# A change to a kernel

A Trainium2 kernel in raw Bass. Each change is traced through the code before it is run; then its result is given, and at the end why.

## The inputs

From the reference program:

~~~python
D_MODEL = 1024
BATCH = 1
SEQ = 256
DEPTH = 2
GRID_W = 64
CTX_LEN = 256
N_MOD = 9
D_FF = 2816
RMS_EPS = 1e-6
NEG_INF = -1e30
ROPE_THETA = 10000.0
N_MIX_GROUPS = 4
GROUP_W = D_MODEL // N_MIX_GROUPS
MIX_W = N_MIX_GROUPS * GROUP_W
MLA_HEADS = 4
MLA_NOPE = 64
MLA_ROPE = 32
MLA_V = GROUP_W // MLA_HEADS
MLA_Q_LORA = 256
MLA_KV_LORA = 128
MLA_QBLK = 128
NAT_HEADS = 4
NAT_HD = GROUP_W // NAT_HEADS
NAT_KR = 8
NAT_KC = 16
GDN_HEADS = 4
GDN_DK = 64
GDN_DV = GROUP_W // GDN_HEADS
GDN_CHUNK = 64
SSM_HEADS = 4
SSM_P = GROUP_W // SSM_HEADS
SSM_GROUPS = 2
SSM_STATE = 128
SSM_CHUNK = 128
CONV_K = 5
MLA_COLS = MLA_Q_LORA + MLA_KV_LORA + MLA_ROPE
NAT_COLS = 3 * GROUP_W
GDN_QK = GDN_HEADS * GDN_DK
GDN_QKV = 2 * GDN_QK + GDN_HEADS * GDN_DV
GDN_COLS = GDN_QKV + GROUP_W + 4 * GDN_HEADS
SSM_XBC = GROUP_W + 2 * SSM_GROUPS * SSM_STATE
SSM_COLS = GROUP_W + SSM_XBC + 2 * SSM_HEADS
IN_COLS = MLA_COLS + NAT_COLS + GDN_COLS + SSM_COLS
~~~

The reference program's inputs, by name, type and shape:

~~~text
x: float32 [1, 256, 1024]
c: float32 [1, 1024]
ctx: float32 [1, 256, 1024]
c_ctx: float32 [1024]
w_mod: float32 [2, 1024, 9216]
b_mod: float32 [2, 9216]
norm_g: float32 [2, 6, 1024]
ffn1_w1: float32 [2, 1024, 2816]
ffn1_w3: float32 [2, 1024, 2816]
ffn1_w2: float32 [2, 2816, 1024]
ffn2_w1: float32 [2, 1024, 2816]
ffn2_w3: float32 [2, 1024, 2816]
ffn2_w2: float32 [2, 2816, 1024]
w_in: float32 [2, 1024, 3256]
w_out: float32 [2, 1024, 1024]
mla_gq: float32 [2, 256]
mla_gkv: float32 [2, 128]
mla_wuq: float32 [2, 256, 384]
mla_wukv: float32 [2, 128, 512]
mla_gout: float32 [2, 256]
nat_rpb: float32 [2, 4, 15, 31]
nat_gout: float32 [2, 256]
gdn_conv_w: float32 [2, 5, 768]
gdn_a_log: float32 [2, 2, 4]
gdn_dt_bias: float32 [2, 2, 4]
gdn_gnorm: float32 [2, 64]
ssm_conv_w: float32 [2, 5, 768]
ssm_conv_b: float32 [2, 768]
ssm_a_log: float32 [2, 2, 4]
ssm_dt_bias: float32 [2, 2, 4]
ssm_d: float32 [2, 4]
ssm_gnorm: float32 [2, 256]
~~~

## The kernel

This version passes the check below. Parts that the changes do not touch are left out, as marked.

~~~python
from contextlib import ExitStack
import numpy as np
import concourse.bass as bass
from concourse import mybir
F32 = mybir.dt.float32
F32R = mybir.dt.float32r
ALU = mybir.AluOpType
ACT = mybir.ActivationFunctionType
AX = mybir.AxisListType.X
P = 128
RING = 4
SLOT = 8 * 272
# ... lines 13 to 23 left out
def constants(grid_w, window, theta, rope, lat):
# ... lines 25 to 40 left out
    first = np.clip(q - window // 2, 0, grid_w - window)
# ... lines 42 to 66 left out
def trunk(nc, out, consts, x, c, ctx, c_ctx, w_mod, b_mod, norm_g, ffn1_w1, ffn1_w3, ffn1_w2,
# ... lines 68 to 70 left out
    LAYERS, D, _ = w_in.shape
    KC = D // P
    FF = ffn1_w1.shape[2]
    FB = FF // P
    LAT, CTX = x.shape[1], ctx.shape[1]
    T = LAT + CTX
    HALF = CTX
    assert LAT == CTX == 256 and D == 1024 and FF == 2816
    NMOD = w_mod.shape[2] // D
# ... lines 80 to 82 left out
    MLA_SCALE, NAT_SCALE, GDN_SCALE = 96 ** -0.5, 64 ** -0.5, 64 ** -0.5
    PARTS = 2
    HB = FB // PARTS
    MOD_PIECES = NMOD * D // 256
    IN_PIECES = [[(1184, 256)], [(1440, 256)], [(1696, 256)], [(1952, 272)], [(2224, 256), (3248, 8)],
                 [(2480, 256)], [(2736, 256)], [(2992, 256)], [(0, 256)], [(256, 160)], [(416, 256)],
                 [(672, 256)], [(928, 256)]]
# ... lines 90 to 96 stand in the diff
    MOD_AFTER = {("up0", 0, 0): ("ffn0", 0), ("up1", 0, 0): ("ffn1", 0)}
    GAP_BEFORE = {("up0", 0, 0): ("start1", 0), ("in", 0): ("gap0", 0), ("up0", 0, 1): ("gap1", 0), ("up0", 1, 0): ("gap2", 0),
                  ("in", 1): ("gap0", 1), ("up0", 1, 1): ("gap1", 1)}
    for l in range(LAYERS):
        stages += [((name, l, 0), count, True) for name, count in FFN_PIECES]
        stages += [(("in", l), len(IN_PIECES), True), (("mix", l), MOD_PLAN["mix", l], False),
                   (("out", l), OUT_PIECES, True)]
        stages += [((name, l, 1), count, True) for name, count in FFN_PIECES]
    PIECES, SPLIT, SPLIT_PIECE = {}, [], []
    def next_piece(name, is_split):
        PIECES.setdefault(name, []).append(len(SPLIT))
        SPLIT.append(len(SPLIT_PIECE) if is_split else None)
        if is_split:
            SPLIT_PIECE.append(len(SPLIT) - 1)
# ... lines 111 to 117 stand in the diff
                    next_piece(GAP_BEFORE[name], False)
    MOD_FIRST, MOD_PIECE = {}, []
    for place, count in MOD_PLAN.items():
        MOD_FIRST[place] = len(MOD_PIECE)
        MOD_PIECE += PIECES.get(place, [None] * count)
# ... lines 123 to 131 stand in the diff
    for place, count in MOD_PLAN.items():
        if place[0] == "mix":
            in_attention, in_levels, in_scan, after_scan = MIX_PIECES[place[1]]
# ... lines 135 to 137 left out
        for part in parts:
# ... lines 139 to 143 left out
        return next((i, first, count) for i, (first, count) in enumerate(MOD_GROUPS) if first <= g < first + count)
    def ends_group(g):
        _, first, count = group_of(g)
        return g == first + count - 1
    es = ExitStack()
    with es:
        ARENA = 30336
        def sb(name, shape):
            return es.enter_context(nc.sbuf_tensor(name, shape, F32))
        arena_at = -(-nc.sbuf_base // 32) * 32
        arena = sb("arena", [P, ARENA])
        uT = sb("uT", [P, KC, T])
# ... lines 156 to 159 left out
        xT = sb("xT", [P, KC, T])
# ... lines 161 to 163 left out
        modT = sb("modT", [P, LAYERS, NMOD * KC, 2])
        gpre = sb("gpre", [P, 3, KC, 2])
# ... lines 166 to 174 left out
        ps = [es.enter_context(nc.psum_tensor(f"bank{b}", [P, 512], F32)) for b in range(8)]
        sems = {}
        def sem(name):
            if name not in sems:
                sems[name] = es.enter_context(nc.semaphore(name))
            return sems[name]
# ... lines 181 to 185 left out
        def view(at, *shape, parts=slice(0, P)):
            n = int(np.prod(shape))
            v = arena[parts, at:at + n]
            if len(shape) == 1:
                return v
            names = "abcd"[:len(shape)]
            return v.rearrange(f"p ({' '.join(names)}) -> p {' '.join(names)}",
                               **{k: s for k, s in zip(names, shape)})
        def rounded(name, at, *shape):
            return nc.alloc_sbuf_tensor_at(name, [P, *shape], F32R, offset=arena_at + 4 * at)
        uh, ul = rounded("uh", 0, KC, T), rounded("ul", 4096, KC, T)
        wh, wl = rounded("wh", 8192, 2, 2048), rounded("wl", 12288, 2, 2048)
# ... lines 198 to 200 left out
        sq = view(16384, KC, T)
        silu_t = view(27648, 2, T)
        sq_in, u_in = view(8192, KC, T), view(0, KC, T)
# ... lines 204 to 267 left out
        wl_out, wh_out = rounded("wl_out", 16384, 1, 2048), rounded("wh_out", 18432, 1, 2048)
        sc_s = uT[:, 4:6, :]
        xdt = uT[:, 6, :].rearrange("p (d n) -> p d n", d=2)
        xdc = uT[:, 7, :].rearrange("p (d n) -> p d n", d=2)
        fin_sq = view(20576, 2, NT, 256)
# ... lines 273 to 279 stand in the diff
        def column_of(g):
            l, p = divmod(g, MOD_PIECES)
            return l, START_COLUMN[g] if g < KC else p
        NORM_AT = (195, 195, 193, 194)
        SETUP_AFTER, X_BANKS = 9, (4, 2, 3, 5, 6, 7, 2, 3)
# ... lines 285 to 297 left out
            def link(ins):
                count[0] += 1
                ins.then_inc(s, 1)
                eng.wait_ge(s, count[0])
            return link
        pieces_done, mods_done = sem("pieces_done"), sem("mods_done")
        wh_ready, wl_ready = sem("wh_ready"), sem("wl_ready")
        uh_ready, ul_ready = sem("uh_ready"), sem("ul_ready")
        ul_pool, x_added = sem("ul_pool"), sem("x_added")
        post_ready, y_gained = sem("post_ready"), sem("y_gained")
        inverse_ready, inverse_spread = sem("inverse_ready"), sem("inverse_spread")
        hh_ready, hl_ready = sem("hh_ready"), sem("hl_ready")
        row_copied, row_turned, mod_copied = sem("row_copied"), sem("row_turned"), sem("mod_copied")
# ... lines 311 to 313 left out
        setup_t = sem("setup_t")
        mod_ready = sem("mod_ready")
        x_ready, x_squared, x_scaled = sem("x_ready"), sem("x_squared"), sem("x_scaled")
        u_dve, u_act = sem("u_dve"), sem("u_act")
        sums_ready, rms_ready = sem("sums_ready"), sem("rms_ready")
        w1_done, silu_done, gated = sem("w1_done"), sem("silu_done"), sem("gated")
# ... lines 320 to 340 left out
        def wait_unit(eng, l, n):
            if n in IN_LAST_UNIT:
                eng.wait_ge(pieces_done, SPLIT[PIECES["in", l][UNITS[n][1]]] + 1)
# ... lines 344 to 354 left out
        KK_BANKS, DECAY_BANKS, MLA_BANKS = ((0, 1), (5, 6)), (2, 7), (3, 4)
        QK_BANKS, VX_BANKS = (4, 7, 5, 6), (5, 6, 4, 7)
# ... lines 357 to 362 stand in the diff
        def first_of(l, dest):
            return first_out(l) if dest in QUERY else 0
# ... lines 365 to 371 left out
        POST_BANK, PRE_BANK = 5, 4
        def split_before(l, j):
            return KC * (4 * l + {0: 0, 1: 1, "out": 2, 2: 3}[j])
# ... lines 375 to 378 left out
        def pre_halves(l, j):
            return halves(l, j == 2)
# ... lines 381 to 386 left out
        def wait_x(eng, q, m):
            if m in POOL_ADDS:
                eng.wait_ge(x_added, len(POOL_ADDS) * q + POOL_ADDS.index(m) + 1)
            else:
                eng.wait_ge(x_ready, (KC - len(POOL_ADDS)) * q + m + 1 - sum(a < m for a in POOL_ADDS))
# ... lines 392 to 394 left out
        def gap_mods(l, j):
            place = (f"gap{j}", l)
# ... lines 397 to 436 left out
        block = es.enter_context(nc.Block())
        @block.sync
        def _(sp):
            def piece(n, srcs):
                if n >= RING:
                    before = SPLIT[n - RING]
                    if before is None:
                        sp.wait_ge(mods_done, MOD_PIECE.index(n - RING) + 1)
                    else:
                        sp.wait_ge(wl_ready, before + 1)
                for dst, src in srcs:
                    sp.dma_start(dst, src).then_inc(weights_landed[n % RING], 16)
# ... lines 449 to 460 left out
            def up_srcs(w1, w3, part):
                def srcs(p, n):
                    dst = ring[:, n % RING, 0:2048].rearrange("p (w k n) -> p w k n", w=2, k=KC)
                    return [(dst[:, i], w[:, :, p * P + part * HB * P:p * P + part * HB * P + P])
                            for i, w in enumerate((w1, w3))]
                return srcs
            def down_srcs(w2, part):
                def srcs(p, n):
                    dst = cols(n, HB, P)
# ... lines 470 to 477 stand in the diff
                    for h in (0, 4):
                        sp.dma_start(dst[:, h:h + 4, :], src[:, h:h + 4, :]).then_inc(sem(f"spare_landed{i}"), 16)
            def ffn(l, f, w1, w3, w2):
                for part in range(PARTS):
                    up, down = up_srcs(rows(w1[l]), rows(w3[l]), part), down_srcs(rows(w2[l]), part)
                    for j, n in enumerate(PIECES[f"up{part}", l, f]):
# ... lines 484 to 491 stand in the diff
                            params(j - 2)
                    for j, n in enumerate(PIECES[f"down{part}", l, f]):
                        piece(n, down(j, n))
            sp.dma_start(cst[:, 0:C_TRI], consts[:, 0:C_TRI]).then_inc(head_in, 16)
            sp.dma_start(cst[:, C_DIR:C_END], consts[:, C_DIR:C_END]).then_inc(head_in, 16)
            sp.dma_start(crow[0:8, :], c_ctx.rearrange("(k p) -> k p", p=P)).then_inc(head_in, 16)
            sp.dma_start(crow[8:16, :], c[0].rearrange("(k p) -> k p", p=P)).then_inc(head_in, 16)
            for t in range(NT):
                src = (ctx if t < 2 else x)[0, (t % 2) * P:(t % 2 + 1) * P, :]
                sp.dma_start(xin[:, t, :], src).then_inc(sem("x_in"), 16)
            mod_pieces(("start", 0))
            for l in range(LAYERS):
                a = prow[:, l, 0, :]
                for dst, src in ((a[0:72], b_mod[l].rearrange("(m p) -> m p", p=P)),
                                 (a[72:120], norm_g[l].rearrange("j (m p) -> (j m) p", p=P))):
                    sp.dma_start(dst, src).then_inc(sem("mod_params_in"), 16)
            def params(i):
                if i == 4:
                    sp.dma_start(cst[:, C_TRI:C_LEV], consts[:, C_TRI:C_LEV]).then_inc(params_in, 16)
                if i == 5:
                    sp.dma_start(cst[:, C_LEV:C_DIR], consts[:, C_LEV:C_DIR]).then_inc(params_in, 16)
# ... lines 513 to 533 left out
            for l in range(LAYERS):
# ... lines 535 to 552 left out
                sp.wait_ge(pieces_done, SPLIT[PIECES["in", l][-1]] + 1)
                with nc.allow_non_contiguous_dma(reason="Toeplitz expansion of the window bias"):
                    for t in range(2):
                        for rq in range(2):
                            for h in range(NH):
# ... lines 558 to 560 left out
                                sp.dma_start(dst, src).then_inc(nat_bias_in, 16)
# ... lines 562 to 567 left out
            sp.wait_ge(sem("out_copied"), 4)
            sp.dma_start(out.rearrange("b (t p) n -> p (b t) n", p=P), view(0, 2, D)).then_inc(sem("stored"), 16)
            sp.wait_ge(sem("stored"), 16)
        @block.tensor
        def _(pe):
            meet = meeting(pe)
            def landed(n):
                pe.wait_ge(weights_landed[n % RING], 32 * (n // RING + 1))
            def setup_x():
                pe.wait_ge(sem("x_in"), 16 * NT)
                for m in range(KC):
                    if m >= 6:
                        pe.wait_ge(sem("x_copied"), m - 4)
                    for t in range(NT):
                        last = pe.transpose(ps[X_BANKS[m]][:, t * P:(t + 1) * P],
                                            xin[:, t, m * P:(m + 1) * P], ident)
                    last.then_inc(setup_t, 1)
            def setup_params(r, bank):
                width = (120, 76)[r]
# ... lines 587 to 590 left out
            def mod_turn(g, bank):
                i, _, count = group_of(g)
                pe.wait_ge(row_copied, i + 1)
                columns = bank[:, 256:256 + 4 * count].rearrange("p (j b v) -> p j b v", b=2, v=2)
                for b in range(2):
                    turned = pe.matmul(columns[:, :, b, :], mod_row[:, b * P:(b + 1) * P],
                                       cst[:, C_SEL:C_SEL + 2 * count], start=True, stop=True)
                turned.then_inc(row_turned, 1)
            def mod_product(g, bank):
                _, first, count = group_of(g)
                n = MOD_PIECE[g]
                if n is None:
                    i = g - MOD_FIRST["spare", 0]
                    pe.wait_ge(sem(f"spare_landed{i}"), 32)
                    weights = spare[i]
                else:
                    landed(n)
                    weights = ring[:, n % RING, :]
                if g == first and first:
                    pe.wait_ge(mod_copied, first)
                for k in range(KC):
                    at = slice(32 * (k % 4), 32 * (k % 4) + 32)
                    own = 30 + 32 * k - 2 * (g - first)
                    product = pe.matmul(bank[at, 256:512], scT[:, own:own + 32], weights[:, k * 256:(k + 1) * 256],
                                        start=g == first and k < 4, stop=g == first + count - 1 and k >= 4)
                product.then_inc(mods_done, 1)
            def mod_group(g, bank):
                _, first, count = group_of(g)
                for i in range(first, first + count):
                    mod_product(i, bank)
                mod_turn(g, bank)
            def spread(n, bank, hs):
# ... lines 623 to 628 left out
                last.then_inc(inverse_spread, 1)
            def token_sums(bank, squares, hs, first, last):
                for i in tiles_of(hs):
                    done = pe.matmul(bank[32 * i:32 * i + 32, 0:P], ones[:, 0:32], squares[:, i * P:(i + 1) * P],
# ... lines 633 to 638 stand in the diff
                done.then_inc(sums_ready, 1)
            def prenorm(l, j, second=None, third=None):
                hs = pre_halves(l, j)
                for m in range(KC):
                    pe.wait_ge(x_squared, 8 * (3 * l + j) + m + 1)
                    done = token_sums(ps[PRE_BANK], squares_of(j)[:, m, :], hs, m == 0, m == KC - 1)
                    if m == 2 and second is not None:
                        mod_product(second, ps[GAP_BANK])
                done.then_inc(sums_ready, 1)
# ... lines 648 to 652 left out
            def postnorm(l, j, first):
# ... lines 654 to 660 left out
                token_sums(ps[POST_BANK], ysq_of(j), hs, False, True).then_inc(sums_ready, 1)
                spread(6 * l + 2 * j + 1, ps[POST_BANK], hs)
            def gap(l, j):
                first, second, third = gap_mods(l, j)
                postnorm(l, j, first)
                if after(l, j)[0] < LAYERS:
                    prenorm(*after(l, j), second, third)
            def split_product(bank, w_parts, x_parts, first, last):
                (w_hi, w_lo), (x_hi, x_lo) = w_parts, x_parts
# ... lines 670 to 689 stand in the diff
                y0 = y_before(l, 2 * f)
                for part in range(PARTS):
# ... lines 692 to 702 stand in the diff
                        for g, k in order:
                            if fresh and g == 0:
                                wait_low(pe, l, 2 * f, k)
                            ws = slice((g * KC + k) * P, (g * KC + k + 1) * P)
                            last = split_product(ps[2 * (j % 2) + g][:, t0:T], (wh[:, b, ws], wl[:, b, ws]),
                                                 (uh[:, k, t0:T], ul[:, k, t0:T]), k == 0, k == KC - 1)
                            if k == KC - 1:
                                last.then_inc((w1_done, pieces_done)[g], 1)
# ... lines 711 to 722 stand in the diff
                        pe.wait_ge(y_copied, y0 + KC * part + j - 1 + Y_CREDIT)
                        for k in range(HB):
                            if j == 0:
                                pe.wait_ge(hl_ready, g0 + k + 1 + GATE_CREDIT)
                            ws = slice(k * P, (k + 1) * P)
# ... lines 728 to 730 left out
            def proj(l):
                def product(n, k):
# ... lines 733 to 737 left out
                    ws = slice(k * pw + c0, k * pw + c0 + w)
# ... lines 739 to 745 left out
                pe.wait_ge(wl_ready, SPLIT[PIECES["in", l][0]] + 1)
# ... lines 747 to 1184 left out
            def out_blocks(l, ms, ks):
                t0 = first_out(l)
                for m in ms:
# ... lines 1188 to 1192 left out
                    high, low = (wh_out[:, 0], wl_out[:, 0]) if j == 0 else (wh[:, split % 2], wl[:, split % 2])
                    for k in ks:
                        if m == 0:
                            out_low(pe, l, k)
                        ws = slice(k * 256 + b * P, k * 256 + (b + 1) * P)
# ... lines 1198 to 1207 left out
            def store():
                for m in range(KC):
                    wait_x(pe, 3 * LAYERS - 1, m)
                for t in range(2):
                    for i in range(2):
                        for m in range(4):
                            last = pe.transpose(ps[2 * t + i][:, m * P:(m + 1) * P],
                                                xT[:, 4 * i + m, CTX + t * P:CTX + (t + 1) * P], ident)
                        last.then_inc(sem("out_turned"), 1)
            pe.wait_ge(head_in, 16 * HEAD_DMAS)
# ... lines 1218 to 1230 stand in the diff
                proj(l)
                meet()
# ... lines 1233 to 1244 left out
        def _(act):
# ... lines 1246 to 1248 left out
            def setup_mod_params():
                act.wait_ge(sem("params_turned"), 1)
                A(prm[:, :, 0:120], ps[2][:, 0:LAYERS * 120].rearrange("p (l n) -> p l n", l=LAYERS), ACT.Copy
                  ).then_inc(sem("params_act"), 1)
# ... lines 1253 to 1260 left out
            def mod_row_out(g, bank):
                i, first, count = group_of(g)
                act.wait_ge(mods_done, first + count)
                if i:
                    act.wait_ge(row_turned, i)
                A(mod_row[:, :], bank[:, 256:512], ACT.Copy).then_inc(row_copied, 1)
            def mod_column_out(g, bank):
                i, first, count = group_of(g)
                act.wait_ge(row_turned, i + 1)
                turned = bank[:, 256:256 + 4 * count]
                if first < KC:
                    m = column_of(first)[1]
                    dst = modT[:, 0, 0:2 * KC, :].rearrange("p (s m) v -> p s m v", s=2)[:, :, 2 * m:2 * m + 2, :]
                    src = turned.rearrange("p (j b v) -> p j b v", b=2, v=2)
                else:
                    dst = modT[:, :, :, :].rearrange("p l m v -> p (l m) v")[:, 2 * first:2 * (first + count), :]
                    src = turned.rearrange("p (m v) -> p m v", v=2)
                A(dst, src, ACT.Copy).then_inc(mod_copied, count)
            def mod_group(g, bank):
                mod_row_out(g, bank)
# ... lines 1281 to 1287 stand in the diff
                act.wait_ge(sums_ready, n + 1)
                at = quadrants(hs)
                A(root[at, :], bank[at, 0:P], ACT.Sqrt, bias=epsc[at, 0:1], scale=1.0 / D).then_inc(rms_ready, 1)
# ... lines 1291 to 1301 left out
            def round_next(l, j):
# ... lines 1303 to 1305 left out
                if j2 == 1:
                    act.wait_ge(pieces_done, SPLIT[PIECES["down1", l, 0][-1]] + 1)
# ... lines 1308 to 1310 left out
            def prenorm(l, j, third=None):
# ... lines 1312 to 1314 left out
                for m in range(KC):
                    wait_x(act, p - 1, m)
                    A(squares_of(j)[:, m, t0:T], xT[:, m, t0:T], ACT.Square).then_inc(x_squared, 1)
                norm(6 * l + 2 * j, ps[PRE_BANK], hs)
# ... lines 1319 to 1347 stand in the diff
                norm(6 * l + 2 * j + 1, ps[POST_BANK], hs)
                for m in range(KC - 2, KC):
                    gain(l, j, m, hs)
                if after(l, j)[0] < LAYERS:
                    prenorm(*after(l, j), third)
            def ffn(l, f, hs):
                t0 = HALF * hs[0]
                i = 2 * l + f
                for part in range(PARTS):
# ... lines 1357 to 1369 stand in the diff
                        if before is not None and ends_group(before):
                            mod_column_out(before, ps[FFN_MOD_BANK])
                        if g is not None and ends_group(g):
                            mod_row_out(g, ps[FFN_MOD_BANK])
# ... lines 1374 to 1386 left out
            def proj(l):
                def convolved(j):
                    for n, unit in enumerate(UNITS):
                        to, b = unit[4]
                        if unit[1] == j and to == "cin":
                            act.wait_ge(conv_done, 12 * l + b + 1)
                            bias = prm[:, l, 180 + b - 6:181 + b - 6] if b >= 6 else 0.0
                            c = convT[:, b, first_of(l, unit[4]):T]
                            A(c, c, ACT.Silu, bias=bias).then_inc(conv_act, 1)
# ... lines 1396 to 1399 left out
                for n, (kind, j, c0, w, (to, b)) in enumerate(UNITS):
# ... lines 1401 to 1404 left out
                    scale = 1.0
# ... lines 1406 to 1412 left out
                    elif to in ("cT", "nqkT"):
                        t0 = first_of(l, (to, b))
                        dst, src = {"cT": cT, "nqkT": nqkT}[to][:, b, t0:T], bank[:, t0:T]
                        scale = NAT_SCALE if to == "nqkT" and b < 2 else 1.0
# ... lines 1417 to 1544 left out
            def att_roots(l):
                act.wait_ge(sem("att_sums"), l + 1)
                at = quadrants(halves(l, True))
                A(att_root[at, :, :], ps[0][at, 0:2 * P].rearrange("p (m n) -> p m n", m=2), ACT.Sqrt,
                  bias=epsc[at, 0:1], scale=1.0 / 256).then_inc(sem("roots_set"), 1)
# ... lines 1550 to 1559 left out
            def exps(bank, dst, t, d, kind, s):
                for h in range(NH):
                    c0 = d * 8 + kind * 4 + h
                    last = A(dst[:, d, h * P:(h + 1) * P], bank[:, h * P:(h + 1) * P], ACT.Exp,
                             bias=gates[:, 1, t, c0:c0 + 1])
# ... lines 1565 to 1605 left out
            def scan(l):
# ... lines 1607 to 1638 left out
                for b in range(4):
                    act.wait_ge(sem("scan_feature_major"), 4 * l + b + 1)
                    A(uh[:, 4 + b, t0:T], ps[b][:, t0:T], ACT.Copy, scale=prm[:, l, NORM_AT[b]:NORM_AT[b] + 1]
                      ).then_inc(uh_ready, 1)
# ... lines 1643 to 1648 left out
            def round_out(l):
                n = PIECES["out", l][0]
                act.wait_ge(weights_landed[n % RING], 32 * (n // RING + 1))
                A(wh_out[:, 0, :], ring[:, n % RING, 0:2048], ACT.Copy).then_inc(wh_ready, 1)
# ... lines 1653 to 1661 left out
            def store():
                for i in range(4):
                    act.wait_ge(sem("out_turned"), i + 1)
                    A(view(i * 512, 512), ps[i][:, :], ACT.Copy).then_inc(sem("out_copied"), 1)
            act.wait_ge(cond_turned, 1)
            act.wait_ge(sem("const_set"), 2)
# ... lines 1668 to 1679 stand in the diff
                proj(l)
                meet()
# ... lines 1682 to 1692 left out
        def _(dve):
            meet = meeting(dve)
            link = linked(dve, sem("dve_link"))
            V = nc.vector
            TT, STT, TS = V.tensor_tensor, V.scalar_tensor_tensor, V.tensor_scalar
# ... lines 1698 to 1701 left out
            def blocks(a):
                return a.rearrange("p (b n) -> p b n", b=2)
            def setup():
                V.memset(epsc[:, 0:1], EPS)
                V.memset(epsc[:, 1:2], EPS * GDN_SCALE ** -2).then_inc(sem("const_set"), 1)
                for n in range(GATE_CREDIT):
                    V.memset(small[:, 52 + n:53 + n], 0.0).then_inc(gated, 1)
# ... lines 1709 to 1711 left out
            def split_rest(n, floats, parts=(wh, wl)):
                dve.wait_ge(wh_ready, SPLIT[n] + 1)
                if SPLIT[n] > 1 and SPLIT_PIECE[SPLIT[n] - 1] in FIRST_PIECES:
                    dve.wait_ge(wl_ready, SPLIT[n])
                at = ring[:, n % RING, 0:floats]
                high, low = parts
                b = SPLIT[n] % 2
# ... lines 1719 to 1731 stand in the diff
            def part(l, i):
                return modT[:, l, i * KC:(i + 1) * KC, :]
            def pre_gains(l, j):
                dve.wait_ge(mod_copied, MOD_PIECES * l + 12 * j + 8)
                both = modT[:, l, 3 * j * KC:(3 * j + 2) * KC, :]
# ... lines 1737 to 1739 left out
                V.memset(small[:, 58:59], 0.0).then_inc(mod_ready, 1)
            def start_gains(i):
                dve.wait_ge(mod_copied, 2 * i + 2)
                at = slice(2 * i, 2 * i + 2)
                both = modT[:, 0, 0:2 * KC, :].rearrange("p (s m) v -> p s m v", s=2)[:, :, at, :]
                bias = prm[:, 0, 0:2 * KC].rearrange("p (s m) -> p s m", s=2)[:, :, at]
                link(TT(both, both, wide(bias, 2), ALU.add))
                link(STT(gpre[:, 0, at], modT[:, 0, KC + 2 * i:KC + 2 * i + 2, :], 1.0,
                         wide(prm[:, 0, 72 + 2 * i:74 + 2 * i], 2), ALU.add, ALU.mult))
                if i == 0:
                    V.memset(small[:, 58:59], 0.0).then_inc(mod_ready, 1)
            def post_gains(l, j):
                dve.wait_ge(mod_copied, MOD_PIECES * l + 12 * j + 12)
# ... lines 1753 to 1756 left out
            def norm(n, hs):
                dve.wait_ge(rms_ready, n + 1)
                at = quadrants(hs)
                V.reciprocal(inverse[at, :], root[at, :]).then_inc(inverse_ready, 1)
            def split_in(l, j):
                split_rest(PIECES["in", l][j], KC * IN_WIDTH[j], (wh_in, wl_in))
            def prenorm(l, j):
                hs = pre_halves(l, j)
                n = 6 * l + 2 * j
# ... lines 1766 to 1793 stand in the diff
                    dve.wait_ge(y_summed, (KC - 2) * q + m - 1)
                dst = yacc if m == 0 else ysq_of(j)
                TT(dst[:, t0:T], y, y, ALU.mult).then_inc(y_sq, 1)
                if 1 <= m < KC - 1:
                    dve.wait_ge(y_sq, KC * q + m + 1)
                    TT(yacc[:, t0:T], yacc[:, t0:T], ysq_of(j)[:, t0:T], ALU.add).then_inc(y_summed, 1)
            def postnorm(l, j, hs):
# ... lines 1801 to 1803 left out
                dve.wait_ge(inverse_spread, n + 1)
                for m in range(KC + 1):
# ... lines 1806 to 1809 left out
                    if m and m - 1 not in POOL_ADDS:
                        dve.wait_ge(y_scaled, KC * q + m)
                        x = xT[:, m - 1, t0:T]
                        TT(x, x, uT[:, m - 1, t0:T], ALU.add).then_inc(x_ready, 1)
            def ffn(l, f, hs):
                t0 = HALF * hs[0]
                i, q = 2 * l + f, 3 * l + 2 * f
                y0 = y_before(l, 2 * f)
                for part in range(PARTS):
# ... lines 1819 to 1832 stand in the diff
                            neg_a()
                    if part == PARTS - 1:
                        post_gains(l, 2 * f)
                    for j in range(KC):
# ... lines 1837 to 1840 left out
                        dve.wait_ge(pieces_done, SPLIT[down[j]] + 1)
# ... lines 1842 to 1845 left out
                        else:
                            TT(y, y, bank, ALU.add).then_inc(y_copied, 1)
# ... lines 1848 to 1895 left out
            def gate_raw(l):
                dve.wait_ge(proj_copied, NU * l + IN_LAST_UNIT[4] + 1)
                for w, raw in enumerate((zgG[:, :, 264:272], zgS[:, :, 256:264])):
                    for d in range(2):
                        bias = gpar[:, l, d * 8 + w * 4:d * 8 + w * 4 + 4].unsqueeze(1).to_broadcast([P, NT, 4])
# ... lines 1901 to 2273 left out
            def out_proj(l, hs):
# ... lines 2275 to 2277 left out
                for m in range(KC):
                    if m % 2 == 0 and m // 2 + 1 < OUT_PIECES:
                        split_rest(PIECES["out", l][m // 2 + 1], 2048)
                    if m % 2:
                        dve.wait_ge(pieces_done, SPLIT[PIECES["out", l][m // 2]] + 1)
                    else:
                        dve.wait_ge(y_mixed, KC // 2 * l + m // 2 + 1)
                    y = uT[:, m, t0:T]
                    V.tensor_copy(y, ps[Y_BANKS[m % 2]][:, t0:T]).then_inc(y_copied, 1)
                    y_block(q, 1, m, y_before(l, 1) + m + 1, y, t0)
                postnorm(l, 1, hs)
# ... lines 2289 to 2297 stand in the diff
                ffn(l, 0, pre_halves(l, 0))
                prenorm(l, 1)
# ... lines 2300 to 2310 left out
        def _(pool):
# ... lines 2312 to 2318 left out
            def blocks(a):
                return a.rearrange("p (b n) -> p b n", b=2)
            def split_first(n, floats, parts=(wh, wl)):
                pool.wait_ge(wh_ready, SPLIT[n] + 1)
                pool.wait_ge(wl_ready, SPLIT[n])
                high, low = parts
# ... lines 2325 to 2499 left out
~~~

## The check

Each version is built for the chip and then run in the instruction-level simulator with its race detector on. The run must end, and the outputs must be finite and agree with the reference within bounds. A version can fail by a data race, a semaphore race, a deadlock, NaN or inf, wrong values, a read of memory that it has not written, or a refusal by the build. The simulator fills memory that was never written with NaN and refuses most reads of bytes that still belong to an earlier tile.

## Change 1, to the kernel above

~~~diff
--- before.py
+++ after.py
@@ -90,7 +90,7 @@
     IN_WIDTH = [sum(w for _, w in ranges) for ranges in IN_PIECES]
     OUT_PIECES = D // 256
     FFN_PIECES = [(f"{way}{part}", count) for part in range(PARTS) for way, count in (("up", HB), ("down", KC))]
-    MOD_PLAN = {("start", 0): 2, ("start1", 0): 1, ("spare", 0): 5, ("ffn0", 0): 9, ("ffn1", 0): 3, ("gap0", 0): 3, ("mix", 0): 27, ("gap1", 0): 3,
+    MOD_PLAN = {("start", 0): 2, ("start1", 0): 1, ("spare", 0): 5, ("ffn0", 0): 8, ("ffn1", 0): 4, ("gap0", 0): 3, ("mix", 0): 27, ("gap1", 0): 3,
                 ("gap2", 0): 3, ("gap0", 1): 3, ("mix", 1): 10, ("gap1", 1): 3}
     assert sum(MOD_PLAN.values()) == LAYERS * MOD_PIECES
     stages = [(("start", 0), MOD_PLAN["start", 0], False)]
@@ -111,7 +111,7 @@
     for name, count, is_split in stages:
         for j in range(count):
             next_piece(name, is_split)
-            if name in MOD_AFTER and 1 <= j <= MOD_PLAN[MOD_AFTER[name]]:
+            if name in MOD_AFTER and 2 <= j < 2 + MOD_PLAN[MOD_AFTER[name]]:
                 next_piece(MOD_AFTER[name], False)
             if name in GAP_BEFORE and j == 0:
                 for _ in range(MOD_PLAN[GAP_BEFORE[name]]):
@@ -123,9 +123,9 @@
     FIRST_PIECES = [PIECES[name][0] for name in PIECES if name[0] in ("up0", "in")]
     def ffn_mod(l, f, part, j):
         place = MOD_AFTER.get((f"up{part}", l, f))
-        if place is None or not 1 <= j <= MOD_PLAN[place]:
+        if place is None or not 2 <= j < 2 + MOD_PLAN[place]:
             return None
-        return MOD_FIRST[place] + j - 1
+        return MOD_FIRST[place] + j - 2
     FFN_MOD_BANK = 6
     MIX_PIECES = ((15, 8, 4, 0), (2, 4, 4, 0))
     MOD_GROUPS, at = [], 0
@@ -273,7 +273,9 @@
         xin = view(0, NT, D)
         prow = view(29184, LAYERS, 2, P)
         crow = view(29696, P)
-        spare = [view(at, 2048) for at in (20480, 22528, 24576, 10240, 14336)]
+        spare = [view(at, 2048) for at in (20480, 22528, 24576, 16384, 18432)]
+        wh_third, wl_third = rounded("wh_third", 23552, 1, 2048), rounded("wl_third", 25600, 1, 2048)
+        ABREAST = 3
         uTf = uT[:, :, :].rearrange("p k t -> p (k t)")
         HEAD_DMAS, MOD_PARAM_DMAS, PARAM_DMAS = 4, LAYERS * 2, 2 + LAYERS * 15
         START_COLUMN = (0, 4, 1, 5, 2, 6, 3, 7)
@@ -357,6 +359,14 @@
         GATE_BANK, CNORM_BANK, CSPREAD_BANKS = 5, 6, (4, 7)
         Y_BANKS = (4, 7)
         Y_CREDIT, GATE_CREDIT = 2, 2
+        def abreast(l, f, part, j):
+            return (l, f, part) == (0, 0, 0) and j < ABREAST
+        def up_bank(l, f, part, j, g):
+            if abreast(l, f, part, j) and j == 2:
+                return ps[(5, 7)[g]]
+            return ps[2 * (j % 2) + g]
+        def up_parts(j):
+            return (wh_third, wl_third) if j == 2 else (wh, wl)
         QUERY = [("cin", 0), ("cin", 1), ("cin", 10), ("cin", 11), ("cT", 0), ("cT", 1), ("nqkT", 0), ("nqkT", 1)]
         def first_out(l):
             return 0 if l < LAYERS - 1 else CTX
@@ -470,8 +480,10 @@
                     return [(dst[:, a:b, :], w2[:, part * HB + a:part * HB + b, p * P:p * P + P])
                             for a, b in ((0, 6), (6, HB))]
                 return srcs
-            def spare_mods():
-                for i in range(MOD_PLAN["spare", 0]):
+            def spare_mods(first, last):
+                for i in range(first, last):
+                    if i == 3:
+                        sp.wait_ge(sums_ready, 1)
                     l, p = column_of(MOD_FIRST["spare", 0] + i)
                     src = rows(w_mod[l])[:, :, p * 256:(p + 1) * 256]
                     dst = spare[i].rearrange("p (k w) -> p k w", k=KC)
@@ -484,8 +496,8 @@
                         piece(n, up(j, n))
                         if j == 0:
                             mod_pieces(GAP_BEFORE.get((f"up{part}", l, f)))
-                        if (l, f, part, j) == (0, 0, 0, 0):
-                            spare_mods()
+                        if abreast(l, f, part, j):
+                            spare_mods(*((0, 1), (1, 3), (3, 5))[j])
                         if ffn_mod(l, f, part, j) is not None:
                             mod_piece(ffn_mod(l, f, part, j))
                         if (l, f, part) == (0, 0, 0) and 2 <= j < 8:
@@ -633,6 +645,7 @@
                                      start=first, stop=last)
                 return done
             def start_sums():
+                pe.wait_ge(sem("x_copied"), 1)
                 for m in range(KC):
                     pe.wait_ge(x_squared, m + 1)
                     done = token_sums(ps[PRE_BANK], squares_of(0)[:, m, :], (0, 1), m == 0, m == KC - 1)
@@ -670,20 +683,40 @@
                 pe.matmul(bank, w_hi, x_hi, start=first, stop=False)
                 pe.matmul(bank, w_hi, x_lo, start=False, stop=False)
                 return pe.matmul(bank, w_lo, x_hi, start=False, stop=last)
-            def first_piece():
-                def blocks(first, last):
+            def first_pieces():
+                def blocks(j, first, last):
+                    pe.wait_ge(wl_ready, j + 1)
+                    high, low = up_parts(j)
                     for k in range(first, last):
                         wait_low(pe, 0, 0, k)
                         for g in range(2):
                             ws = slice((g * KC + k) * P, (g * KC + k + 1) * P)
-                            done = split_product(ps[g][:, :], (wh[:, 0, ws], wl[:, 0, ws]), (uh[:, k, :], ul[:, k, :]),
-                                                 k == 0, k == KC - 1)
+                            done = split_product(up_bank(0, 0, 0, j, g)[:, :], (high[:, j % 2, ws], low[:, j % 2, ws]),
+                                                 (uh[:, k, :], ul[:, k, :]), k == 0, k == KC - 1)
                             if k == KC - 1:
                                 done.then_inc((w1_done, pieces_done)[g], 1)
-                mod_group(4, ps[7])
-                blocks(0, 2)
-                mod_group(6, ps[6])
-                blocks(2, 8)
+                bank = ps[FFN_MOD_BANK]
+                blocks(0, 0, 4)
+                blocks(1, 0, 2)
+                mod_product(4, bank)
+                mod_product(5, bank)
+                blocks(1, 2, 4)
+                mod_turn(5, bank)
+                blocks(0, 4, 6)
+                blocks(1, 4, 6)
+                blocks(2, 0, 4)
+                mod_product(6, bank)
+                mod_product(7, bank)
+                blocks(2, 4, 6)
+                mod_turn(7, bank)
+                for j in range(ABREAST):
+                    blocks(j, 6, 8)
+            def ffn_mod_work(l, f, part, j):
+                g, before = ffn_mod(l, f, part, j), ffn_mod(l, f, part, j - 1)
+                if g is not None:
+                    mod_product(g, ps[FFN_MOD_BANK])
+                if before is not None and ends_group(before):
+                    mod_turn(before, ps[FFN_MOD_BANK])
             def ffn(l, f, hs):
                 t0 = HALF * hs[0]
                 i = 2 * l + f
@@ -692,11 +725,14 @@
                     g0 = FB * i + HB * part
                     for j, n in enumerate(PIECES[f"up{part}", l, f]):
                         b = SPLIT[n] % 2
+                        if abreast(l, f, part, j):
+                            if j == 0:
+                                first_pieces()
+                            else:
+                                ffn_mod_work(l, f, part, j)
+                            continue
                         pe.wait_ge(wl_ready, SPLIT[n] + 1)
                         pe.wait_ge(gated, g0 + j - 1 + GATE_CREDIT)
-                        if (l, f, part, j) == (0, 0, 0, 0):
-                            first_piece()
-                            continue
                         fresh = part == 0 and j == 0
                         order = [(g, k) for k in range(KC) for g in range(2)] if fresh else [
                             (g, k) for g in range(2) for k in range(KC)]
@@ -711,12 +747,7 @@
                         if (l, f, part, j) == (0, 0, 0, SETUP_AFTER):
                             pe.wait_ge(params_in, 16 * PARAM_DMAS)
                             setup_params(1, ps[POST_BANK])
-                        g = ffn_mod(l, f, part, j)
-                        if g is not None:
-                            mod_product(g, ps[FFN_MOD_BANK])
-                        before = ffn_mod(l, f, part, j - 1)
-                        if before is not None and ends_group(before):
-                            mod_turn(before, ps[FFN_MOD_BANK])
+                        ffn_mod_work(l, f, part, j)
                     for j, n in enumerate(PIECES[f"down{part}", l, f]):
                         b = SPLIT[n] % 2
                         pe.wait_ge(wl_ready, SPLIT[n] + 1)
@@ -1218,13 +1249,14 @@
             pe.transpose(ps[1][:, 0:16], crow[0:16, :], ident[0:16, 0:16]).then_inc(cond_turned, 1)
             setup_x()
             pe.wait_ge(cond_ready, 1)
-            mod_group(0, ps[0])
             start_sums()
+            mod_product(0, ps[0])
+            mod_product(1, ps[0])
             pe.wait_ge(sem("mod_params_in"), 16 * MOD_PARAM_DMAS)
             setup_params(0, ps[2])
+            mod_turn(1, ps[0])
             spread(0, ps[PRE_BANK], (0, 1))
-            mod_group(2, ps[6])
-            pe.wait_ge(mod_copied, 4)
+            mod_group(2, ps[FFN_MOD_BANK])
             for l in range(LAYERS):
                 ffn(l, 0, pre_halves(l, 0))
                 gap(l, 0)
@@ -1281,7 +1313,9 @@
                 mod_column_out(g, bank)
             def round_piece(n, floats, high=wh):
                 act.wait_ge(weights_landed[n % RING], 32 * (n // RING + 1))
-                if SPLIT[n] >= 2:
+                if SPLIT[n] == 2:
+                    act.wait_ge(mods_done, 6)
+                if SPLIT[n] > 2:
                     act.wait_ge(pieces_done, SPLIT[n] - 1)
                 A(high[:, SPLIT[n] % 2, 0:floats], ring[:, n % RING, 0:floats], ACT.Copy).then_inc(wh_ready, 1)
             def norm(n, bank, hs):
@@ -1319,29 +1353,47 @@
                 if third is not None:
                     mod_row_out(third, ps[GAP_BANK])
                 prenorm_blocks(l, j, third)
-            def prenorm_blocks(l, j, third=None):
+            def block(l, j, m):
                 hs = pre_halves(l, j)
                 t0 = HALF * hs[0]
                 p = 3 * l + j
                 u, high = (u_in, uTh) if j == 1 else (uT, uh)
-                act.wait_ge(mod_ready, p + 1)
+                act.wait_ge(x_scaled, 8 * p + m + 1)
+                for h in hs if m % 2 else hs[:-1]:
+                    at = slice(h * HALF, (h + 1) * HALF)
+                    last = A(u[:, m, at], u[:, m, at], ACT.Identity, scale=gpre[:, j, m, h:h + 1],
+                             bias=modT[:, l, 3 * j * KC + m, h:h + 1])
+                if m % 2 or 0 in hs:
+                    link(last)
+                if m % 2 == 0:
+                    act.wait_ge(u_dve, 4 * p + m // 2 + 1)
+                A(high[:, m, t0:T], u[:, m, t0:T], ACT.Copy).then_inc(uh_ready, 1)
+            def prenorm_blocks(l, j, third=None):
+                act.wait_ge(mod_ready, 3 * l + j + 1)
                 for m in range(KC):
-                    if p == 0 and m == 2:
-                        mod_group(4, ps[7])
-                    if p == 0 and m == 6:
-                        mod_group(6, ps[6])
-                    act.wait_ge(x_scaled, 8 * p + m + 1)
-                    for h in hs if m % 2 else hs[:-1]:
-                        at = slice(h * HALF, (h + 1) * HALF)
-                        last = A(u[:, m, at], u[:, m, at], ACT.Identity, scale=gpre[:, j, m, h:h + 1],
-                                 bias=modT[:, l, 3 * j * KC + m, h:h + 1])
-                    if m % 2 or 0 in hs:
-                        link(last)
-                    if m % 2 == 0:
-                        act.wait_ge(u_dve, 4 * p + m // 2 + 1)
-                    A(high[:, m, t0:T], u[:, m, t0:T], ACT.Copy).then_inc(uh_ready, 1)
+                    block(l, j, m)
                     if m == 1 and third is not None:
                         mod_column_out(third, ps[GAP_BANK])
+            def start_blocks():
+                act.wait_ge(mod_ready, 1)
+                up, bank = PIECES["up0", 0, 0], ps[FFN_MOD_BANK]
+                block(0, 0, 0)
+                block(0, 0, 1)
+                mod_group(2, bank)
+                block(0, 0, 2)
+                block(0, 0, 3)
+                round_piece(up[1], 2048)
+                mod_group(4, bank)
+                block(0, 0, 4)
+                block(0, 0, 5)
+                round_piece(up[2], 2048, wh_third)
+                mod_group(6, bank)
+                block(0, 0, 6)
+                block(0, 0, 7)
+            def setup_squares():
+                for m in range(KC):
+                    act.wait_ge(sem("x_copied"), m + 1)
+                    A(sq[:, m, :], xT[:, m, :], ACT.Square).then_inc(x_squared, 1)
             def gap(l, j):
                 third = gap_mods(l, j)[-1]
                 hs = post_halves(l, j)
@@ -1357,13 +1409,13 @@
                     up, down = PIECES[f"up{part}", l, f], PIECES[f"down{part}", l, f]
                     g0 = FB * i + HB * part
                     for j in range(HB):
-                        if j < HB - 1:
+                        if j < HB - 1 and not abreast(l, f, part, j + 1):
                             round_piece(up[j + 1], 2048)
-                        else:
+                        elif j == HB - 1:
                             round_piece(down[0], HB * P)
                         act.wait_ge(w1_done, g0 + j + 1)
                         act.wait_ge(hl_ready, g0 + j - 1 + GATE_CREDIT)
-                        A(silu_t[:, j % 2, t0:T], ps[2 * (j % 2)][:, t0:T], ACT.Silu).then_inc(silu_done, 1)
+                        A(silu_t[:, j % 2, t0:T], up_bank(l, f, part, j, 0)[:, t0:T], ACT.Silu).then_inc(silu_done, 1)
                         act.wait_ge(gated, g0 + j + 1 + GATE_CREDIT)
                         A(hh[:, j, t0:T], silu_t[:, j % 2, t0:T], ACT.Copy).then_inc(hh_ready, 1)
                         before, g = ffn_mod(l, f, part, j - 1), ffn_mod(l, f, part, j)
@@ -1668,12 +1720,13 @@
             A(scT[:, 30:30 + 32 * KC].rearrange("p (k w) -> p w k", w=32)[:, 0:2, :], ps[1][:, 0:16].rearrange("p (v k) -> p v k", v=2),
               ACT.Silu).then_inc(cond_ready, 1)
             load_sqrt()
-            mod_group(0, ps[0])
+            setup_squares()
+            norm(0, ps[PRE_BANK], (0, 1))
+            mod_row_out(1, ps[0])
+            setup_mod_params()
+            mod_column_out(1, ps[0])
             round_piece(PIECES["up0", 0, 0][0], 2048)
-            norm(0, ps[PRE_BANK], (0, 1))
-            setup_mod_params()
-            mod_group(2, ps[6])
-            prenorm_blocks(0, 0)
+            start_blocks()
             for l in range(LAYERS):
                 ffn(l, 0, pre_halves(l, 0))
                 gap(l, 0)
@@ -1719,13 +1772,9 @@
                 TT(low[:, b, 0:floats], at, high[:, b, 0:floats].bitcast(F32), ALU.subtract
                    ).then_inc(wl_ready, 1)
             def setup_x():
-                for m in range(KC + 1):
-                    if m < KC:
-                        dve.wait_ge(setup_t, m + 1)
-                        V.tensor_copy(xT[:, m, :], ps[X_BANKS[m]][:, :]).then_inc(sem("x_copied"), 1)
-                    if m:
-                        dve.wait_ge(sem("x_copied"), m)
-                        TT(sq[:, m - 1, :], xT[:, m - 1, :], xT[:, m - 1, :], ALU.mult).then_inc(x_squared, 1)
+                for m in range(KC):
+                    dve.wait_ge(setup_t, m + 1)
+                    V.tensor_copy(xT[:, m, :], ps[X_BANKS[m]][:, :]).then_inc(sem("x_copied"), 1)
             def neg_a():
                 dve.wait_ge(sem("params_act"), 2)
                 TS(gpar[:, :, 16:32], gpar[:, :, 16:32], -1.0, None, ALU.mult)
@@ -1766,28 +1815,45 @@
                 pre_gains(l, j)
                 norm(n, hs)
                 prenorm_blocks(l, j)
-            def prenorm_blocks(l, j):
+            def scale_block(l, j, m):
                 hs = pre_halves(l, j)
                 t0 = HALF * hs[0]
-                p, n = 3 * l + j, 6 * l + 2 * j
+                p, u = 3 * l + j, u_in if j == 1 else uT
+                TT(u[:, m, t0:T], xT[:, m, t0:T], ps[PRE_BANK][:, t0:T], ALU.mult).then_inc(x_scaled, 1)
+                if m % 2 == 0:
+                    dve.wait_ge(x_scaled, 8 * p + m + 1)
+                    TS(u[:, m, CTX:T], u[:, m, CTX:T], gpre[:, j, m, 1:2],
+                       modT[:, l, 3 * j * KC + m, 1:2], ALU.mult, ALU.add).then_inc(u_dve, 1)
+            def low_block(l, j, b):
+                t0 = HALF * pre_halves(l, j)[0]
                 u, high, low = (u_in, uTh, ul_in) if j == 1 else (uT, uh, ul)
-                dve.wait_ge(inverse_spread, n + 1)
+                dve.wait_ge(uh_ready, split_before(l, j) + b + 1)
+                TT(low[:, b, t0:T], u[:, b, t0:T], high[:, b, t0:T].bitcast(F32), ALU.subtract
+                   ).then_inc(ul_pool if b % 2 else ul_ready, 1)
+            def prenorm_blocks(l, j):
+                p = 3 * l + j
+                dve.wait_ge(inverse_spread, 6 * l + 2 * j + 1)
                 for m in range(KC + 1):
                     if m < KC:
-                        if p:
-                            wait_x(dve, p - 1, m)
-                        elif m % 2 == 0:
-                            start_gains(m // 2)
-                        TT(u[:, m, t0:T], xT[:, m, t0:T], ps[PRE_BANK][:, t0:T], ALU.mult).then_inc(x_scaled, 1)
-                        if m % 2 == 0:
-                            dve.wait_ge(x_scaled, 8 * p + m + 1)
-                            TS(u[:, m, CTX:T], u[:, m, CTX:T], gpre[:, j, m, 1:2],
-                               modT[:, l, 3 * j * KC + m, 1:2], ALU.mult, ALU.add).then_inc(u_dve, 1)
+                        wait_x(dve, p - 1, m)
+                        scale_block(l, j, m)
                     if m:
-                        b = m - 1
-                        dve.wait_ge(uh_ready, split_before(l, j) + b + 1)
-                        TT(low[:, b, t0:T], u[:, b, t0:T], high[:, b, t0:T].bitcast(F32), ALU.subtract
-                           ).then_inc(ul_pool if b % 2 else ul_ready, 1)
+                        low_block(l, j, m - 1)
+            def start_blocks():
+                up = PIECES["up0", 0, 0]
+                dve.wait_ge(inverse_spread, 1)
+                for i in range(KC // 2):
+                    start_gains(i)
+                    scale_block(0, 0, 2 * i)
+                    scale_block(0, 0, 2 * i + 1)
+                    if i == 0:
+                        split_rest(up[0], 2048)
+                    low_block(0, 0, 2 * i)
+                    low_block(0, 0, 2 * i + 1)
+                    if i == 1:
+                        split_rest(up[1], 2048)
+                    if i == 2:
+                        split_rest(up[2], 2048, (wh_third, wl_third))
             def y_block(q, j, m, y1, y, t0):
                 dve.wait_ge(y_copied, y1 + Y_CREDIT)
                 if m >= 2:
@@ -1819,14 +1885,14 @@
                     up, down = PIECES[f"up{part}", l, f], PIECES[f"down{part}", l, f]
                     g0 = FB * i + HB * part
                     for j in range(HB):
-                        if j < HB - 1:
+                        if j < HB - 1 and not abreast(l, f, part, j + 1):
                             split_rest(up[j + 1], 2048)
-                        else:
+                        elif j == HB - 1:
                             split_rest(down[0], HB * P)
                         dve.wait_ge(pieces_done, SPLIT[up[j]] + 1)
                         dve.wait_ge(silu_done, g0 + j + 1)
                         ht = silu_t[:, j % 2, t0:T]
-                        TT(ht, ht, ps[2 * (j % 2) + 1][:, t0:T], ALU.mult).then_inc(gated, 1)
+                        TT(ht, ht, up_bank(l, f, part, j, 1)[:, t0:T], ALU.mult).then_inc(gated, 1)
                         dve.wait_ge(hh_ready, g0 + j + 1)
                         TT(hl[:, j, t0:T], ht, hh[:, j, t0:T].bitcast(F32), ALU.subtract).then_inc(hl_ready, 1)
                         if (l, f, part, j) == (0, 0, 0, SETUP_AFTER):
@@ -2289,9 +2355,8 @@
             setup()
             setup_x()
             norm(0, (0, 1))
-            split_rest(PIECES["up0", 0, 0][0], 2048)
             dve.wait_ge(sem("params_act"), 1)
-            prenorm_blocks(0, 0)
+            start_blocks()
             for l in range(LAYERS):
                 if l:
                     prenorm(l, 0)
~~~

### Trace

1. Hunks in order.
 - MOD_PLAN: ffn0 9→8, ffn1 3→4; both sums stay 12.
 - Piece order and ffn_mod: mod pieces follow up pieces from j=2 instead of 1.
 - spare slots 3 and 4 move to arena 16384 and 18432. New wh_third is at 23552 and wl_third at 25600, 2048 words each.
 - abreast, up_bank and up_parts: j=2 uses banks 5 and 7.
 - spare_mods: split by j, with a sums_ready wait at i=3.
 - PE: start_sums waits x_copied; first_pieces; ffn_mod_work; new start order.
 - ACT: round_piece wait, start_blocks, setup_squares, ffn loop, start order.
 - DVE: setup_x loses the squares; scale_block, low_block, start_blocks, ffn loop.

2. Arena map in words. uh is 0–4095, ul 4096–8191, wh 8192–12287, wl 12288–16383, sq 16384–20479, spare0 20480–22527, spare1 22528–24575, spare2 24576–26623, silu_t 27648–28671, prow 29184. wh_third covers 23552–25599 and wl_third 25600–27647. So wh_third overlaps the second half of spare1 and the first half of spare2; wl_third overlaps spare2's second half and ends exactly where silu_t begins. Order is therefore needed between the products that read spare1 and spare2 and the writes of the third pieces.

3. Which products read the spares? MOD_FIRST: start holds groups 0–1, start1 holds 2, spare holds 3–7, so spare i is product 3+i. spare1 is product 4 and spare2 is product 5. wh_third is written by `round_piece(up[2], 2048, wh_third)`. SPLIT[up[2]] is 2, so it runs `act.wait_ge(mods_done, 6)`, meaning products 0 to 5 are done. That closes the write after read. DVE's wl_third follows `dve.wait_ge(wh_ready, SPLIT[n] + 1)`, and so follows it too.

4. `high[:, SPLIT[n] % 2, 0:floats]` with split 2 gives index 0, which fits the shape [P,1,2048]. PE uses `high[:, j % 2, ws]` with j=2, index 0. Both hold. In split_rest, b = 0 likewise.

5. Does skipping `pieces_done >= SPLIT[n]-1` matter at split 2? The destination is wh_third, not wh slot 0, so no reader is displaced. Split 3 (up[3]) writes wh[:,1], read by piece 1, under `act.wait_ge(pieces_done, 2)`. pieces_done increments in order 0, 1, 2 from the final `for j in range(ABREAST)`, so 2 means piece 1 has finished. Split 4 writes wh[:,0], whose last reader is piece 0, under a wait for 3, which is stronger. Split 2 stays in wh_third. The wl slots follow wh_ready.

6. spare3 and spare4 (16384–20479) overlay sq. sq blocks are read by start_sums; `sp.wait_ge(sums_ready, 1)` follows the last of them. spare3 is DMA'd for j=2, since (3,5) is passed at j=2. Is wl_out (16384) used later only? Yes, in the out stage. ACT's sq writes precede the sums. xin is view(0, NT, D), 0–4095, and is used before uh. All hold.

7. Could SP deadlock? Piece order is start 0,1, up0 piece 0, start1 product 2, up0 pieces 1 and 2, then the first ffn0 piece. Indices: 0,1,2,3 fill the ring. up[1]=4 needs n-RING=0 with mods_done 1. up[2]=5 needs mods_done 2. The sums_ready wait then stands ahead of spare3. The next piece, ffn0[0]=6, needs SPLIT of piece 2, i.e. wl_ready 1. up[3]=7 needs piece 3 (group 2): MOD_PIECE.index(3)+1 = 3. None needs later SP work. Landing counts: up pieces use two DMAs, matching 32 per piece.

8. PE order: setup_x, cond_ready, start_sums (needs x_copied 1 and x_squared 1–8 from ACT). ACT runs cond_ready, load_sqrt, setup_squares, norm. DVE copies all x, and PE's X_BANKS reuse waits x_copied. PRE_BANK is 4; X_BANKS[0] is 4, and the x_copied 1 wait covers block 0's copy. The race detector might object to block 0's bank; the wait closes it.

9. Products 0 and 1 go to ps[0] columns 256–511. cond_turned wrote ps[1] only. mod_row_out(1) waits mods_done first+count. This assumes groups (0,1), (2,3), (4,5), (6,7); the mod_group(0), (2), (4), (6) calls in the passing code support that. mod_turn(1) waits row_copied 1. ACT's mod_row_out(1) precedes setup_mod_params; PE's setup_params(0, ps[2]) precedes mod_turn(1). ps[2] is also X_BANKS[1] and [6]; it is drained by x_copied. Does PE see that drain? x_squared 8 implies x_copied 8 through ACT. Closed.

10. mod_turn(1) also signals row_turned, then spread(0) waits inverse_ready from DVE norm, which waits rms_ready from ACT norm. ACT norm only needs sums_ready. No cycle.

11. mod_group(2, bank 6): bank 6 was X_BANKS[4], drained. mod_product(2): `pe.wait_ge(mod_copied, first)` needs 2, from ACT mod_column_out(1), which needs row_turned 1. Good. Product 3 needs spare_landed0, DMA'd at j=0.

12. ACT start_blocks: mod_ready 1 from DVE start_gains(0) (mod_copied 2). Block 0 needs x_scaled 1 and u_dve; DVE scale_block 0 gives both. Block 1: x_scaled 2. DVE then calls split_rest(up[0]) on wh_ready 1, which ACT issued before start_blocks. low_block waits uh_ready 1 and 2. ACT mod_group(2) waits mods_done 4; PE produces that without ACT beyond mod_copied 2. start_gains(1) waits mod_copied 4. Then blocks 2 and 3, and round_piece(up[1]): split 1, no extra wait; weights landed.

13. PE first_pieces: blocks(0,0,4) needs wl_ready 1 and lows 0–3. DVE at i=1 does low 2 and 3 and split_rest(up[1]). blocks(1,0,2) needs wl_ready 2. Products 4 and 5 wait mod_copied 4 and the spares. ACT mod_group(4) waits mods_done 6, then its copy raises row_copied. PE blocks(1,2,4), mod_turn(5) need row_copied 3. Then blocks(0,4,6) needs lows 4–5: DVE start_gains(2) waits mod_copied 6 and ACT supplies it after row_turned 3. DVE split_rest(up[2]) needs wh_ready 3, from ACT after block 5. blocks(2,0,4) needs wl_ready 3. Products 6, 7 need mod_copied 6 and spare3/4; turn(7) follows; start_gains(3) needs 8. The chain ends.

14. In split_rest, `SPLIT[n] > 1 and SPLIT_PIECE[SPLIT[n] - 1] in FIRST_PIECES`: for up[2], SPLIT 2, SPLIT_PIECE[1] is up[1], not a first piece. No pool split interferes. Pool's split_first with up0's first piece is for later ffn calls; for split 0 the former code already used split_rest.

15. Banks 0–3 for pieces 0 and 1: banks 0,1 and 2,3; 5,7 for piece 2. Piece 0 writes ps[0] with start at k=0 over the bank. Does ps[0] still hold group 0's turned columns? ACT mod_column_out(1) reads ps[0]; PE waited mod_copied 2 in product 2. ps[2] is read by ACT's setup_mod_params, which precedes mod_column_out(1) on ACT. ACT completion order: each waits on semaphores; mod_copied is a later increment on the same strict FIFO engine. The Trainium skill calls ACT strict FIFO. Bank 1 was read by the scT activation; cond_ready covers it if it trails. Banks 5 and 7 were X_BANKS only.

16. Do three piece accumulations interleave within one bank? Each piece owns two banks, so first_mm clears no other group's bits. Bank 6 alternates group 4–5, then the turn at 256.., as in the earlier mod_group: the turn's start clears bits after the product finished. Product 6 starts after mod_copied 6, so ACT has read it.

17. After first_pieces, ffn_mod_work at j=1 gives none, at j=2 product 8 in bank 6. Product 8, first of its group, waits mod_copied 8. ACT supplies that in start_blocks' mod_group(6). Bank 5's later use is setup_params(1, POST_BANK) at j=9, after gated waits (j=3 onward); `pe.wait_ge(gated, g0+j-1+2)` at j=9 requires ten gates, covering piece 2's DVE read of bank 7; silu's read of 5 precedes gated.

18. At j=3, PE waits gated 4, i.e. gates 0 and 1 done, and writes banks 2,3 of piece 1. j=4 writes banks 0,1 under gated 5. Good. silu_t is shared by j%2: ACT's wait hl_ready g0+j-1+2 covers j-2. silu_t at 27648 merely borders wl_third.

19. What of ARENA words 23552–27647 reused by hh/hl, whose offsets are left out? hh must lie where the spares were not, or be ordered after them. The passing code's spares occupied 20480–26623 up to product 5 and the first piece, while gating started with hh[0]. In the new code, wh_third is read by blocks(2,6,8) and hh[0] is written once w1_done 1 and gated hold, which can be during blocks(2,6,8). If hh[:,0] began at 23552, a race would follow. hh is HB·T = 11·512 = 5632 words, hl the same; 16384+5632 = 22016 and +5632 = 27648, exactly silu_t's start. So hh is presumably 16384–22015 and hl 22016–27647.

20. Under that layout hl[:,j] is 22016+512j: wh_third begins at j=3 (23552) and wl_third at j=10 minus (25600 = j 7). hl[3] is written after gate 3, whose pieces_done for up[3] is 4, after piece 2. Exactly fitted. hh[0..] at 16384 overlays spare3 (products 6, 7 finished earlier in PE order; hh[0] follows w1_done 1, after both). spare1's first half, 22528–23551, is hl 1–2, after product 4. Closed.

21. The squares' engine changed from DVE to ACT; the Square function shares table filler, and pe waits the same x_squared. ACT reads xT after x_copied m+1. Next u writes: uT scale_block reads xT, PRE_BANK after inverse_spread. x_scaled pacing: DVE scales 2i and 2i+1 at once, and low_block waits uh_ready 2i+1. start_gains biases modT in place, with ACT reading columns only after x_scaled. u_dve increments stay one per even m. The even block's DVE half and ACT half are disjoint.

22. Norm on ACT before round_piece: epsc needs const_set 2, which ACT waits. modT shift reads at start_gains(1..3) use link. DVE's own TS reading gpre follows links. No fault emerges. Riskiest is wh_third over spare1/spare2, closed by `act.wait_ge(mods_done, 6)`; what remains are unseen lines such as hh's offsets and the group list. A pass is forecast.

Verdict before the run: it passes the check (chance of passing: 77 in 100).

### Result

The version passed the check. It also gave the right result on a Trainium2 chip.

## Why change 1 passed

A near version failed with a data race:

~~~text
PsumBankConflict: PSUM bank conflict (core 0): Activation READ(bank4) and the earlier DVE READ(bank4) both use PSUM bank 4, partitions 0-31, and nothing orders them: the earlier instruction is DVE instruction #9 and engine Activation is only synchronized with DVE instructions through #2.
Prior Instruction I-15591 : DVE TensorCopy wait:S[setup_t]>=1 out=[dt.float32@xT_set:[[4096, 128], [1, 512]]] in=[dt.float32@bank4_set:[[512, 128], [1, 512]]]  update:S[x_copied]++1
[cut]
~~~

From that version to this one:

~~~diff
--- before.py
+++ after.py
@@ -591,5 +591,4 @@
                     if m >= 6:
                         pe.wait_ge(sem("x_copied"), m - 4)
-                        pe.wait_ge(x_squared, m - 4)
                     for t in range(NT):
                         last = pe.transpose(ps[X_BANKS[m]][:, t * P:(t + 1) * P],
@@ -1394,6 +1393,6 @@
             def setup_squares():
                 for m in range(KC):
-                    act.wait_ge(setup_t, m + 1)
-                    A(sq[:, m, :], ps[X_BANKS[m]][:, :], ACT.Square).then_inc(x_squared, 1)
+                    act.wait_ge(sem("x_copied"), m + 1)
+                    A(sq[:, m, :], xT[:, m, :], ACT.Square).then_inc(x_squared, 1)
             def gap(l, j):
                 third = gap_mods(l, j)[-1]
~~~

The easiest place to break is the move of the squares from DVE to ACT. DVE's `V.tensor_copy(xT[:, m, :], ps[X_BANKS[m]][:, :])` reads bank 4 when m is 0. The passing ACT loop does `act.wait_ge(sem("x_copied"), m + 1)` and squares `xT[:, m, :]`. It therefore starts after that block's copy and touches no PSUM at this point.

In the near version ACT waited only for `setup_t` and read `ps[X_BANKS[m]]`, the bank DVE was copying. Both engines were released by the same PE increment, with nothing between them. The message names that pair: an Activation READ and the DVE TensorCopy READ, both on bank 4, with ACT synchronised with DVE only through instruction #2. The message supplies the rule that this is a conflict even for two reads. The Trainium skill's PSUM page agrees: ScalarE and VectorE reading one bank and quadrant together raise a collision.

The same wait also lets PE rely on the squares. `x_squared` reaching 8 implies all eight copies are done, so banks 2 and 6 are drained before PE writes them again after `start_sums`.

The new third-piece buffers are safe for a separate reason. `wh_third` overlays spares read by products 4 and 5, and `act.wait_ge(mods_done, 6)` holds its write back until both have finished.

The trace in hindsight. The forecast was right. Step 21 holds the deciding fact: "ACT reads xT after x_copied m+1". Steps 8 and 9 add the bank waits on PE. Step 22 ranked the `wh_third` overlap as riskiest. That is a real hazard and step 3 closes it, but the near run broke at the squares.

Step 17 is false in "requires ten gates": the wait is for the value 10, of which `GATE_CREDIT` supplies 2, so 8 real gates are required. Piece 2's gate is still covered.

Step 20 is false in "wl_third at j=10 minus": 22016 + 512·7 = 25600, so it starts at j=7, as its own bracket says.

Steps 19 and 20 guessed the offsets of hh and hl. Steps 9, 13, 14 and 17 rested partly on left-out lines. The pass supports these without printing them.

To carry over. When work that reads a PSUM bank moves to a second engine, check that it waits for the first reader's completion, or reads the SBUF copy, rather than only for the PE write: two engines reading one bank and quadrant at once conflict too.
